# A change to a kernel

A Trainium2 kernel in Tile for eight cores. Each change is traced through the code before it is run; then its result is given, and at the end why.

## The inputs

From the reference program:

~~~python
D_MODEL = 1024
BATCH = 1
SEQ = 1024
DEPTH = 1
CHUNK = 64
POOL_WIDTH = 512
POOL_WINDOWS = (2, 4, 8, 16)
POOL_GROUPS = len(POOL_WINDOWS)
POOL_GROUP_DIM = POOL_WIDTH // POOL_GROUPS
HEAD_DIM = 64
N_Q_HEADS = 8
N_KV_HEADS = 2
GQA_GROUP = N_Q_HEADS // N_KV_HEADS
WINDOW = 128
WINDOW_CHUNKS = WINDOW // CHUNK
ROPE_THETA = 500000.0
ROT_DIM = HEAD_DIM // 4
Q_WIDTH = N_Q_HEADS * HEAD_DIM
KV_WIDTH = N_KV_HEADS * HEAD_DIM
IN_WIDTH = POOL_WIDTH + Q_WIDTH + 2 * KV_WIDTH + 2 * D_MODEL
SPLITS = (POOL_WIDTH,
          POOL_WIDTH + Q_WIDTH,
          POOL_WIDTH + Q_WIDTH + KV_WIDTH,
          POOL_WIDTH + Q_WIDTH + 2 * KV_WIDTH,
          POOL_WIDTH + Q_WIDTH + 2 * KV_WIDTH + D_MODEL)
PEER_HEADS = 8
PEER_QDIM = 256
PEER_HALF = PEER_QDIM // 2
N_KEYS = 128
N_EXPERTS = N_KEYS * N_KEYS
PEER_TOPK = 16
PEER_BLOCK = 128
EPS = 1e-6
kernel_name = "chunk_causal_pool_swa_peer_hybrid"
_drawn_inputs = setup_float32
def setup_float32(seed: int = 0) -> dict:
    key = jax.random.key(0)
    ks = jax.random.split(key, 17)
    f32 = jnp.float32
    n = lambda k, shape: jax.random.normal(k, shape, f32)
    return {
        "x": n(ks[0], (BATCH, SEQ, D_MODEL)),
        "g_mix": 1.0 + 0.02 * n(ks[1], (DEPTH, D_MODEL)),
        "w_in": n(ks[2], (DEPTH, D_MODEL, IN_WIDTH)) * D_MODEL ** -0.5,
        "w_pool_grp": n(ks[3], (DEPTH, POOL_GROUPS, POOL_GROUP_DIM, POOL_GROUP_DIM)) * POOL_GROUP_DIM ** -0.5,
        "pool_scale": 1.0 + 0.02 * n(ks[4], (DEPTH, POOL_WIDTH)),
        "attn_sinks": 0.5 * n(ks[5], (DEPTH, N_Q_HEADS)),
        "w_branch_pool": n(ks[6], (DEPTH, POOL_WIDTH, D_MODEL)) * POOL_WIDTH ** -0.5,
        "w_branch_attn": n(ks[7], (DEPTH, Q_WIDTH, D_MODEL)) * Q_WIDTH ** -0.5,
        "w_out": n(ks[8], (DEPTH, D_MODEL, D_MODEL)) * D_MODEL ** -0.5,
        "g_ffn": 1.0 + 0.02 * n(ks[9], (DEPTH, D_MODEL)),
        "w_peer_q": n(ks[10], (DEPTH, D_MODEL, PEER_HEADS * PEER_QDIM)) * D_MODEL ** -0.5,
        "peer_keys_1": n(ks[11], (DEPTH, N_KEYS, PEER_HALF)) * PEER_HALF ** -0.5,
        "peer_keys_2": n(ks[12], (DEPTH, N_KEYS, PEER_HALF)) * PEER_HALF ** -0.5,
        "expert_down": n(ks[13], (DEPTH, N_EXPERTS, D_MODEL)) * D_MODEL ** -0.5,
        "expert_up": n(ks[14], (DEPTH, N_EXPERTS, D_MODEL)) * PEER_HEADS ** -0.5,
        "g_final": 1.0 + 0.02 * n(ks[15], (D_MODEL,)),
    }
def setup_float32(seed=0):
    import zlib
    import numpy as np
    out = dict(_drawn_inputs(seed))
    spreads = {}
    factors = {'g_mix': 2.83, 'pool_scale': 9.47, 'attn_sinks': 64.0, 'g_final': 23.536, 'g_ffn': 22.391}
    for name, (base, spread) in spreads.items():
        noise = np.random.default_rng([zlib.crc32(name.encode()), seed]).standard_normal(out[name].shape)
        drawn = base * np.exp(spread * noise) if base else spread * noise
        out[name] = __import__('jax').numpy.asarray(drawn.astype(out[name].dtype))
    for name, factor in factors.items():
        out[name] = (out[name] * factor).astype(out[name].dtype)
    return out
def setup_inputs():
    return {k: jnp.asarray(v).astype(jnp.bfloat16) for k, v in setup_float32(0).items()}
~~~

## The kernel

This version passes the check below. Parts that the changes do not touch are left out, as marked.

~~~python
import numpy as np
import ml_dtypes
import concourse.bass as bass
import concourse.tile as tile
from concourse import mybir
BF = mybir.dt.bfloat16
F32 = mybir.dt.float32
I32 = mybir.dt.int32
ACTF = mybir.ActivationFunctionType
ALU = mybir.AluOpType
AX = mybir.AxisListType
CORES = ("core_a", "core_b", "hbm")
GROUPS = [list(range(8))]
CAND = [(0, 1, 16), (1, 2, 8), (2, 3, 5), (3, 4, 4), (4, 5, 3), (5, 8, 2), (8, 16, 1)]
NCAND = sum((a1 - a0) * nb for a0, a1, nb in CAND)
def input_shard_spec():
    return {
        "expert_down": (None, CORES, None),
        "expert_up": (None, CORES, None),
        "w_peer_q": (None, None, CORES),
    }
def _tables():
# ... lines 23 to 46 left out
    sel = np.zeros((128, 2, 32), np.float32)
# ... lines 48 to 59 left out
class _Mem:
    def __init__(self, pool, ranges):
        self.pool = pool
        self.free = [[a * 1024, b * 1024] for a, b in ranges]
    def tile(self, shape, dtype, name, at=None):
        n = int(np.prod(shape[1:])) * (2 if dtype == BF else 4)
        n = (n + 31) // 32 * 32
        if at is None:
            for r in self.free:
                if r[1] - r[0] >= n:
                    off = r[0]
                    r[0] += n
                    break
            else:
                raise ValueError(f"no room for {name}: {n}")
        else:
            off = int(at * 1024)
        return self.pool.tile(shape, dtype, name=name, offset=off)
def kernel(tc, ins, outs):
# ... lines 79 to 91 left out
    sy, ve, sc, pe, gp = nc.sync, nc.vector, nc.scalar, nc.tensor, nc.gpsimd
# ... lines 93 to 98 left out
    with ExitStack() as top:
        cp = top.enter_context(tc.tile_pool(name="const", bufs=1))
        def load(t, src, eng=sy):
            eng.dma_start(out=t, in_=src)
        tps = top.enter_context(tc.tile_pool(name="tps", bufs=2, space=bass.MemoryType.PSUM))
        ps = pps = top.enter_context(tc.tile_pool(name="ps", bufs=3, space=bass.MemoryType.PSUM))
        pb = top.enter_context(tc.tile_pool(name="pb", bufs=3, space=bass.MemoryType.PSUM))
        mp = top.enter_context(tc.tile_pool(name="mem", bufs=1))
        pp = _Mem(mp, [(132, 160)])
        pl = _Mem(mp, [(116, 132), (160, 188)])
        x_own = cp.tile([128, 1024], BF, name="x_own")
        x_win = pp.tile([128, 1024], BF, name="x_win")
        w_qkv = pp.tile([128, 8, 768], BF, name="w_qkv", at=64)
        idb = cp.tile([128, 128], BF, name="idb")
# ... lines 113 to 120 left out
        rope_o = pp.tile([128, 32], F32, name="rope_o")
        rope_w = pp.tile([64, 32], F32, name="rope_w")
        vecs = pp.tile([12, 128], BF, name="vecs")
        load(vecs[0:8], ins["g_mix"][0].rearrange("(k p) -> k p", p=128), gp)
        load(vecs[8:12], ins["pool_scale"][0].rearrange("(k p) -> k p", p=128), gp)
        sk_all = pp.tile([128, 8], BF, name="sk_all")
# ... lines 127 to 129 left out
        maskr = pp.tile([128, 64], BF, name="maskr")
        load(maskr[:], mask_d[bass.ds(pid, 1), :].to_broadcast((128, 64)))
        w_p = pp.tile([128, 8, 512], BF, name="w_p", at=76)
        load(w_p[:], w_in[:, :, 0:512])
        w_gp = pp.tile([128, 8, 1024], BF, name="w_gp", at=32)
        load(w_gp[:], w_in[:, :, 1280:2304])
        w_grp = pl.tile([128, 4, 128], BF, name="w_grp")
        band = pl.tile([128, 4, 128], BF, name="band")
        bandh = pl.tile([64, 4, 128], BF, name="bandh")
# ... lines 139 to 141 left out
        w_ga = pp.tile([128, 8, 1024], BF, name="w_ga", at=48)
        load(w_ga[:], w_in[:, :, 2304:3328])
        w_bp = pp.tile([128, 4, 1024], BF, name="w_bp", at=84)
        load(w_bp[:], ins["w_branch_pool"][0].rearrange("(g d) n -> d g n", g=4))
        w_ba = pp.tile([128, 4, 1024], BF, name="w_ba", at=92)
# ... lines 147 to 149 left out
        w_out = pp.tile([128, 8, 1024], BF, name="w_out", at=100)
# ... lines 151 to 153 left out
        g_ffn = pl.tile([128, 1024], BF, name="g_ffn")
        load(g_ffn[:], ins["g_ffn"][0:1, :].to_broadcast((128, 1024)))
        kb = cp.tile([128, 2, 128], BF, name="kb")
        load(kb[:, 0], ins["peer_keys_1"][0])
        load(kb[:, 1], ins["peer_keys_2"][0])
        wq = pp.tile([128, 8, 256], BF, name="wq", at=0)
        load(wq[:], ins["w_peer_q"][0].rearrange("(k p) n -> p k n", p=128))
        dn = ins["expert_down"][0].rearrange("(e p) d -> p e d", p=128)
        D = [pp.tile([128, 4, 1024], BF, name=f"D{q}", at=32 + 8 * q) for q in range(4)]
        for q in range(2):
            load(D[q][:], dn[:, 4 * q:4 * q + 4])
        cslot = cp.tile([128, NCAND], I32, name="cslot")
        load(cslot[:], cslot_d[:, :])
        sinkt = pp.tile([128, 2, 2, 2], BF, name="sinkt")
# ... lines 168 to 171 left out
        iota_k = cp.tile([128, 128], I32, name="iota_k")
        gp.iota(iota_k[:], pattern=[[1, 128]], base=0, channel_multiplier=0)
        iota_e = cp.tile([128, 128, 16], BF, name="iota_e")
        gp.tensor_copy(iota_e[:], iota_k[:].unsqueeze(2).to_broadcast((128, 128, 16)))
        nhalf = cp.tile([128, 2], F32, name="nhalf")
        gp.memset(nhalf[:], -0.5)
        wu = cp.tile([128, 256], BF, name="wu")
        ve.memset(wu[:], 0.0)
        wu_ps = pb.tile([128, 256], F32, name="wu_ps", tag="pb")
        for _ in range(28):
            pe.matmul(wu_ps[:], lhsT=wu[:, 0:128], rhs=wu[:], start=True, stop=True)
        def rstd(r, ss, p0=0, ss2=None):
            ve.tensor_scalar(out=r, in0=ss, scalar1=1e-6 if ss2 is None else ss2, scalar2=None if ss2 is None else 1e-6,
                             op0=ALU.add, op1=ALU.bypass if ss2 is None else ALU.add)
            gp.tensor_tensor(out=r, in0=r, in1=nhalf[p0:p0 + r.shape[0], 0:r.shape[1]], op=ALU.pow)
        def mean_sq(junk, x, acc):
            sc.activation(junk, x, ACTF.Square, scale=1.0 / 32, accum_out=acc)
        junk = pl.tile([128, 1024], F32, name="junk")
        hT = pp.tile([128, 8, 192], BF, name="hT")
        gT = pp.tile([128, 12], F32, name="gT")
        tpv = tps.tile([128, 8, 128], BF, name="tp", tag="tp")
# ... lines 193 to 195 left out
        tp1 = tps.tile([128, 8, 128], BF, name="tp", tag="tp")
        for k in range(8):
            pe.transpose(tp1[:, k], x_own[:, 128 * k:128 * k + 128], idb[:])
        ve.tensor_tensor(out=hT[:, :, 64:192], in0=tp1[:], in1=gT[:, 0:8].unsqueeze(2).to_broadcast((128, 8, 128)),
                         op=ALU.mult)
        tp2 = tps.tile([128, 8, 128], BF, name="tp", tag="tp")
        for k in range(8):
            pe.transpose(tp2[:, k, 0:64], x_win[0:64, 128 * k:128 * k + 128], idb[0:64, 0:64])
        ve.tensor_tensor(out=hT[:, :, 0:64], in0=tp2[:, :, 0:64],
                         in1=gT[:, 0:8].unsqueeze(2).to_broadcast((128, 8, 64)), op=ALU.mult)
        ssx = pp.tile([128, 2], F32, name="ssx")
        r2 = pp.tile([128, 2], F32, name="r2")
# ... lines 208 to 210 left out
        rh = pp.tile([128, 1], F32, name="rh")
        ve.tensor_scalar(out=rh[:], in0=r2[:, 0:1], scalar1=0.5, scalar2=None, op0=ALU.mult)
        r_o, r_w = r2[:, 0:1], r2[:, 1:2]
        def mm8(ps, lo, hi, w, c0, c1):
            for k in range(8):
                pe.matmul(ps, lhsT=hT[:, k, lo:hi], rhs=w[:, k, c0:c1], start=(k == 0), stop=(k == 7))
        q_ps = pps.tile([128, 512], F32, name="q_ps", tag="ps")
        mm8(q_ps[:], 64, 192, w_qkv, 0, 512)
        kv_ps = pps.tile([128, 512], F32, name="kv_ps", tag="ps")
        mm8(kv_ps[:, 0:256], 64, 192, w_qkv, 512, 768)
        kvw_ps = pps.tile([128, 512], F32, name="kvw_ps", tag="ps")
        mm8(kvw_ps[:, 0:256], 0, 128, w_qkv, 512, 768)
        q_sb = pp.tile([128, 4, 2, 64], BF, name="q_sb")
        k_sb = pp.tile([128, 2, 64], BF, name="k_sb")
        kw_sb = pp.tile([64, 2, 64], BF, name="kw_sb")
        v_own = pp.tile([128, 128], BF, name="v_own")
        v_win = pp.tile([128, 128], BF, name="v_win")
        def rope(ps, nh, n, tab, r, tag):
            a = pl.tile([n, nh, 16], F32, name="ra_" + tag)
            b = pl.tile([n, nh, 16], F32, name="rb_" + tag)
            bc = lambda lo, hi: tab[:, lo:hi].unsqueeze(1).to_broadcast((n, nh, hi - lo))
            for o, i, lo, hi in ((a[:], ps[:, :, 0:16], 0, 16), (b[:, :, 0:8], ps[:, :, 8:16], 16, 24),
                                 (b[:, :, 8:16], ps[:, :, 0:8], 24, 32)):
                ve.scalar_tensor_tensor(out=o, in0=i, scalar=r, in1=bc(lo, hi), op0=ALU.mult, op1=ALU.mult)
            return a, b
# ... lines 236 to 245 left out
        ve.tensor_tensor(out=k_sb[:, :, 0:16], in0=a[:], in1=b[:], op=ALU.add)
        sc.mul(kw_sb[:, :, 16:64], kvw[:, :, 16:64], r_w[0:64])
        a, b = rope(kvw, 2, 64, rope_w[:], r_w[0:64], "kw")
        ve.tensor_tensor(out=kw_sb[:, :, 0:16], in0=a[:], in1=b[:], op=ALU.add)
        sc.mul(v_own[:], kv_ps[:, 128:256], r_o)
        sc.mul(v_win[:], kvw_ps[:, 128:256], r_w)
        qT = pp.tile([128, 2, 4, 64], BF, name="qT")
        kT = pp.tile([128, 192], BF, name="kT")
        tp3 = tps.tile([128, 8, 128], BF, name="tp", tag="tp")
# ... lines 255 to 261 left out
        exps = pp.tile([128, 8, 128], BF, name="exps")
        mx = pp.tile([128, 8], F32, name="mx")
        negm = pp.tile([128, 8], F32, name="negm")
        rs = pp.tile([128, 8], F32, name="rs")
        es = pp.tile([128, 8], F32, name="es")
        rinv = pp.tile([128, 8], F32, name="rinv")
        PT = pp.tile([128, 8, 128], BF, name="PT")
# ... lines 269 to 271 left out
        for g in range(2):
            h4 = slice(4 * g, 4 * g + 4)
            s_ps = pb.tile([128, 2, 2, 128], F32, name="s_ps", tag="pb")
# ... lines 275 to 282 left out
            ve.scalar_tensor_tensor(out=mx[:, h4], in0=mx[:, h4], scalar=0.125, in1=sk8[:, h4], op0=ALU.mult, op1=ALU.max)
            ve.tensor_scalar(out=negm[:, h4], in0=mx[:, h4], scalar1=-1.0, scalar2=None, op0=ALU.mult)
            for bk in range(4 * g, 4 * g + 4):
                sc.activation(exps[:, bk], s_ps[:, bk // 2 % 2, bk % 2], ACTF.Exp, bias=negm[:, bk:bk + 1],
                              scale=0.125, accum_out=rs[:, bk:bk + 1])
            ve.tensor_tensor(out=es[:, h4], in0=sk8[:, h4], in1=mx[:, h4], op=ALU.subtract)
            sc.activation(es[:, h4], es[:, h4], ACTF.Exp)
            ve.tensor_tensor(out=rs[:, h4], in0=rs[:, h4], in1=es[:, h4], op=ALU.add)
            ve.reciprocal(rinv[:, h4], rs[:, h4])
            ve.tensor_tensor(out=exps[:, h4], in0=exps[:, h4], in1=rinv[:, h4].unsqueeze(2).to_broadcast((128, 4, 128)),
                             op=ALU.mult)
        pw_ps = pps.tile([128, 512], F32, name="pw_ps", tag="ps")
        mm8(pw_ps[0:64], 0, 64, w_p, 0, 512)
        p_ps = pps.tile([128, 512], F32, name="p_ps", tag="ps")
        mm8(p_ps[:], 64, 192, w_p, 0, 512)
        p_hi = pp.tile([128, 512], BF, name="p_hi")
        p_lo = pp.tile([128, 512], BF, name="p_lo")
        pw_hi = pp.tile([64, 512], BF, name="pw_hi")
        pw_lo = pp.tile([64, 512], BF, name="pw_lo")
        sc.mul(p_hi[:], p_ps[:], r_o)
        ve.scalar_tensor_tensor(out=p_lo[:], in0=p_ps[:], scalar=r_o, in1=p_hi[:], op0=ALU.mult, op1=ALU.subtract)
        sc.mul(pw_hi[:], pw_ps[0:64], r_w[0:64])
        ve.scalar_tensor_tensor(out=pw_lo[:], in0=pw_ps[0:64], scalar=r_w[0:64], in1=pw_hi[:], op0=ALU.mult,
                                op1=ALU.subtract)
        pl_ps = pb.tile([128, 4, 128], F32, name="pl_ps", tag="pb")
        for g in range(4):
            cs = slice(128 * g, 128 * g + 128)
            pe.matmul(pl_ps[:, g], lhsT=p_hi[:, cs], rhs=band[:, g], start=True, stop=False)
            pe.matmul(pl_ps[:, g], lhsT=p_lo[:, cs], rhs=band[:, g], start=False, stop=False)
            pe.matmul(pl_ps[:, g], lhsT=pw_hi[:, cs], rhs=bandh[:, g], start=False, stop=False)
            pe.matmul(pl_ps[:, g], lhsT=pw_lo[:, cs], rhs=bandh[:, g], start=False, stop=True)
        pl_hi = pp.tile([128, 4, 128], BF, name="pl_hi")
        pl_lo = pp.tile([128, 4, 128], BF, name="pl_lo")
        sc.copy(pl_hi[:], pl_ps[:])
        ve.tensor_tensor(out=pl_lo[:], in0=pl_ps[:], in1=pl_hi[:], op=ALU.subtract)
        yg_ps = pb.tile([128, 4, 128], F32, name="yg_ps", tag="pb")
        for g in range(4):
            pe.matmul(yg_ps[:, g], lhsT=w_grp[:, g], rhs=pl_hi[:, g], start=True, stop=False)
            pe.matmul(yg_ps[:, g], lhsT=w_grp[:, g], rhs=pl_lo[:, g], start=False, stop=True)
        yg = pp.tile([128, 4, 128], F32, name="yg")
        yg_hi = pp.tile([128, 4, 128], BF, name="yg_hi")
        yg_lo = pp.tile([128, 4, 128], BF, name="yg_lo")
        ve.tensor_tensor(out=yg[:], in0=yg_ps[:], in1=psc.unsqueeze(2).to_broadcast((128, 4, 128)), op=ALU.mult)
        sc.copy(yg_hi[:], yg[:])
        ve.tensor_tensor(out=yg_lo[:], in0=yg[:], in1=yg_hi[:], op=ALU.subtract)
        tp4 = tps.tile([128, 8, 128], BF, name="tp", tag="tp")
        for bk in range(8):
            pe.transpose(tp4[:, bk], exps[:, bk], idb[:])
        ve.tensor_copy(PT[:], tp4[:])
        a_ps = pb.tile([128, 4, 128], F32, name="a_ps", tag="pb")
        for c in range(2):
            v = v_win if c == 0 else v_own
            for g in range(2):
                for jp in range(2):
                    pe.matmul(a_ps[64 * g:64 * g + 64, 2 * jp:2 * jp + 2, 64 * c:64 * c + 64],
                              lhsT=v[:, 64 * g:64 * g + 64], rhs=PT[:, 4 * g + 2 * c + jp],
                              start=True, stop=True)
        aT = pp.tile([128, 4, 128], BF, name="aT")
        ve.tensor_copy(aT[:], a_ps[:])
        th = {}
        for nm, w in (("gp", w_gp), ("ga", w_ga)):
            for hf in range(2):
                g_ps = pps.tile([128, 512], F32, name="g_ps", tag="ps")
                mm8(g_ps[:], 64, 192, w, 512 * hf, 512 * hf + 512)
                th[nm, hf] = pl.tile([128, 512], F32, name=f"th_{nm}{hf}")
                sc.activation(th[nm, hf][:], g_ps[:], ACTF.Tanh, scale=rh[:])
        m_sb = pl.tile([128, 1024], BF, name="m_sb")
        mT = pl.tile([128, 8, 128], BF, name="mT")
        for hf in range(2):
            cs = slice(512 * hf, 512 * hf + 512)
            yp_ps = pb.tile([128, 512], F32, name="yp_ps", tag="pb")
            for g in range(4):
                pe.matmul(yp_ps[:], lhsT=yg_hi[:, g], rhs=w_bp[:, g, cs], start=(g == 0), stop=False)
                pe.matmul(yp_ps[:], lhsT=yg_lo[:, g], rhs=w_bp[:, g, cs], start=False, stop=(g == 3))
            ya_ps = pb.tile([128, 512], F32, name="ya_ps", tag="pb")
            for g in range(4):
                pe.matmul(ya_ps[:], lhsT=aT[:, g], rhs=w_ba[:, g, cs], start=(g == 0), stop=(g == 3))
            t0, t1 = th["gp", hf], th["ga", hf]
            ve.scalar_tensor_tensor(out=t1[:], in0=t1[:], scalar=1.0, in1=ya_ps[:], op0=ALU.add, op1=ALU.mult)
            ve.scalar_tensor_tensor(out=t0[:], in0=t0[:], scalar=1.0, in1=yp_ps[:], op0=ALU.add, op1=ALU.mult)
            ve.tensor_tensor(out=m_sb[:, cs], in0=t0[:], in1=t1[:], op=ALU.add)
            tp5 = tps.tile([128, 8, 128], BF, name="tp", tag="tp")
            for k in range(4 * hf, 4 * hf + 4):
                pe.transpose(tp5[:, k], m_sb[:, 128 * k:128 * k + 128], idb[:])
            sc.copy(mT[:, 4 * hf:4 * hf + 4], tp5[:, 4 * hf:4 * hf + 4])
        x1 = cp.tile([128, 1024], F32, name="x1")
        ssf = pl.tile([128, 2], F32, name="ssf")
        r_f = cp.tile([128, 1], F32, name="r_f")
        o_pss = [pps.tile([128, 512], F32, name="o_ps", tag="ps") for _ in range(2)]
# ... lines 372 to 376 left out
        hf32 = pl.tile([128, 1024], F32, name="hf32")
        hb = pl.tile([128, 1024], BF, name="hb")
        h_T = cp.tile([128, 8, 128], BF, name="h_T")
        for hf in range(2):
            cs = slice(512 * hf, 512 * hf + 512)
            ve.scalar_tensor_tensor(out=x1[:, cs], in0=o_pss[hf][:], scalar=0.5, in1=x_own[:, cs], op0=ALU.mult, op1=ALU.add)
            mean_sq(junk[:, cs], x1[:, cs], ssf[:, hf:hf + 1])
            (gp, ve)[hf].tensor_tensor(out=hf32[:, cs], in0=x1[:, cs], in1=g_ffn[:, cs], op=ALU.mult)
        rstd(r_f[:], ssf[:, 0:1], 0, ssf[:, 1:2])
        ve.tensor_scalar(out=hb[:, 0:512], in0=hf32[:, 0:512], scalar1=r_f[:], scalar2=None, op0=ALU.mult)
        sc.mul(hb[:, 512:1024], hf32[:, 512:1024], r_f[:])
        for hf in range(2):
            tp6 = tps.tile([128, 8, 128], BF, name="tp", tag="tp")
            for k in range(4):
                kk = 4 * hf + k
                pe.transpose(tp6[:, k], hb[:, 128 * kk:128 * kk + 128], idb[:])
            (ve.tensor_copy, sc.copy)[hf](h_T[:, 4 * hf:4 * hf + 4], tp6[:, 0:4])
        ep = _Mem(mp, [(184, 189)])
        hA = ep.tile([128, 8, 8, 128], BF, name="hA", at=64)
        GrP = [ep.tile([128, 2, 8, 16, 16], BF, name=f"GrP{g}", at=(80, 88, 132, 140)[g]) for g in range(4)]
        Gr = [GrP[j // 2][:, j % 2] for j in range(8)]
        Yr = [ep.tile([128, 1024], BF, name=f"Yr{j}", at=96 + 2 * j if j < 2 else 144 + 2 * j) for j in range(8)]
        Or = hA[:].rearrange("p r k t -> p r (k t)")
        up_src = ins["expert_up"][0].rearrange("(e p) d -> p e d", p=128)
        cc = top.enter_context(tc.collective(
            replica_groups=GROUPS, sems=27,
            shared_outs=[hA[:]] + [t[:] for t in GrP] + [t[:] for t in Yr]))
        sh, sx, sg, sY, sO = cc.sems[0:4], cc.sems[4], cc.sems[5:13], cc.sems[13:22], cc.sems[22:27]
        for qk in range(4):
            kh = slice(2 * qk, 2 * qk + 2)
            cc.remote_dma_broadcast_einops(hA[:, :, kh], h_T[:, kh], remote_sem=sh[qk], repeat="R p k t -> S p R k t")
        for q in (2, 3):
            gp.tensor_copy(D[q][0:1, 0, 0:8], h_T[0:1, 0, 0:8])
            load(D[q][:], dn[:, 4 * q:4 * q + 4])
        g_fin = cp.tile([128, 1024], BF, name="g_fin")
        sel = cp.tile([128, 2, 32], BF, name="sel")
        load(g_fin[:], ins["g_final"][:].unsqueeze(0).to_broadcast((128, 1024)))
        load(sel[:], sel_d[:, :, :])
        kT2 = ep.tile([128, 2, 128], BF, name="kT2")
        tpk = tps.tile([128, 8, 128], BF, name="tp", tag="tp")
        for i in range(2):
            pe.transpose(tpk[:, i], kb[:, i], idb[:])
        ve.tensor_copy(kT2[:], tpk[:, 0:2])
        PEO = mybir.EngineType.PE
        acts = [ep.tile([128, 4, 8, 128], BF, name=f"act{q}", at=100 + 8 * q) for q in range(4)]
        dTs = {}
        top.enter_context(tc.manual_schedule(engines={PEO}))
        def down_t(e):
            tpd = tps.tile([128, 8, 128], BF, name="tp", tag="tp")
            for k in range(8):
                pe.transpose(tpd[:, k], D[e // 4][:, e % 4, 128 * k:128 * k + 128], idb[:])
            dTs[e] = ep.tile([128, 8, 128], BF, name=f"dT{e}", at=108 + 2 * e if e < 4 else 16 + 2 * (e % 6) if e % 6 < 4 else 172 + 2 * (e % 6))
            (sc.copy if e > 7 or e % 2 else ve.tensor_copy)(dTs[e][:], tpd[:])
        aps = {}
        def down_mm(e, hf, ks=range(8)):
            if ks[0] == 0:
                aps[0] = ps.tile([128, 4, 128], F32, name="ac_ps", tag="ps")
            for k in ks:
                pe.matmul(aps[0][:], lhsT=dTs[e][:, k], rhs=hA[:, 4 * hf:4 * hf + 4, k], start=(k == 0), stop=(k == 7))
            if ks[-1] == 7:
                sc.activation(acts[e // 4][:, e % 4, 4 * hf:4 * hf + 4], aps[0][:], ACTF.Gelu_apprx_tanh)
        AB = {}
        def onehot(j):
            tt = slice(16 * j, 16 * j + 16)
            A = ep.tile([128, 128, 16], BF, name=f"A{j}", at=(160, 24)[j % 2])
            B = ep.tile([128, 128, 16], BF, name=f"B{j}", at=(164, 28)[j % 2])
            bc = lambda i: slots[:, i, tt].unsqueeze(1).to_broadcast((128, 128, 16))
            ve.tensor_tensor(out=B[:], in0=iota_e[:], in1=bc(1), op=ALU.is_equal)
            ve.tensor_tensor(out=A[:], in0=iota_e[:], in1=bc(0), op=ALU.is_equal)
            ve.tensor_tensor(out=A[:], in0=A[:], in1=bc(2), op=ALU.mult)
            AB[j] = A, B, ep.tile([128, 128, 16], BF, name=f"Gs{j}", at=168 + 4 * (j % 2))
        def gmat(j, q):
            A, B, Gs = AB[j]
            g_ps = pb.tile([128, 4, 128], F32, name="gg_ps", tag="pb")
            for t in range(4):
                pe.matmul(g_ps[:, t], lhsT=B[:, :, 4 * q + t], rhs=A[:, :, 4 * q + t], start=True, stop=True)
            (sc.copy if q % 2 else ve.tensor_copy)(Gs[:, :, 4 * q:4 * q + 4].rearrange("p i t -> p t i"), g_ps[:])
            if q == 3:
                cc.remote_dma_broadcast_einops(Gr[j], Gs[:], remote_sem=sg[j], rearrange="R p (S i) t -> S p R i t",
                                               sizes={"i": 16})
        for e in range(8):
            down_t(e)
        sp = ep.tile([128, 16, 128], F32, name="sp", at=124)
        qh = ep.tile([128, 2, 1024], BF, name="qh", at=116)
        ql = ep.tile([128, 2, 1024], BF, name="ql", at=120)
        q_pss = [(ps, pb)[i % 2].tile([128, 512], F32, name="pq_ps", tag=("ps", "pb")[i % 2]) for i in range(4)]
        for kh in range(4):
            cc.wait_inc(sh[kh], 16, acquire=[hA[:, :, 2 * kh:2 * kh + 2]])
            for th_ in range(2):
                for f in range(2):
# ... lines 467 to 469 left out
        for th_ in range(2):
            for f in range(2):
                cs = slice(512 * th_, 512 * th_ + 512)
                sc.copy(qh[:, f, cs], q_pss[2 * th_ + f][:])
                ve.tensor_tensor(out=ql[:, f, cs], in0=q_pss[2 * th_ + f][:], in1=qh[:, f, cs], op=ALU.subtract)
        v16 = ep.tile([128, 16, 16], F32, name="v16")
        def scores(t2):
            s_ps = pb.tile([128, 4, 128], F32, name="ps_ps", tag="pb")
            for i in range(4):
                tk, f = 2 * t2 + i // 2, i % 2
                ts_ = slice(128 * tk, 128 * tk + 128)
                pe.matmul(s_ps[:, i], lhsT=qh[:, f, ts_], rhs=kT2[:, f], start=True, stop=False)
                pe.matmul(s_ps[:, i], lhsT=ql[:, f, ts_], rhs=kT2[:, f], start=False, stop=True)
            for i in range(4):
                ve.scalar_tensor_tensor(
# ... lines 485 to 491 left out
        def select():
            ii = ep.tile([128, 16, 16], I32, name="ii", at=4)
            ve.tensor_scalar(out=ii[:], in0=v16[:].bitcast(I32), scalar1=127, scalar2=None, op0=ALU.bitwise_and)
            i16x = ep.tile([128, 2, 16, 8, 16], BF, name="i16x", at=116)
            iv = ii[:].rearrange("p (h f) a -> p f a h", f=2)
            for f in range(2):
                gp.tensor_copy(i16x[:, f], iv[:, f].unsqueeze(3).to_broadcast((128, 16, 8, 16)))
            cand = ep.tile([128, 8, NCAND], F32, name="cand", at=5)
            vv = v16[:].rearrange("p (h f) a -> p f h a", f=2)
            k0 = 0
            for a0, a1, nb in CAND:
# ... lines 503 to 505 left out
                i1 = vv[:, 1, :, 0:nb].unsqueeze(2).to_broadcast((128, 8, na, nb))
                ve.tensor_tensor(out=o, in0=i0, in1=i1, op=ALU.add)
                k0 += na * nb
            ve.scalar_tensor_tensor(
                out=cand[:].bitcast(I32), in0=cand[:].bitcast(I32), scalar=-256,
                in1=cslot[:].unsqueeze(1).to_broadcast((128, 8, NCAND)), op0=ALU.bitwise_and, op1=ALU.bitwise_or)
            t16 = ep.tile([128, 8, 16], F32, name="t16")
            for h in range(8):
                ve.max(out=t16[:, h, 0:8], in_=cand[:, h])
                ve.match_replace(out=cand[:, h], in_to_replace=t16[:, h, 0:8], in_values=cand[:, h], imm_value=-3e38)
                ve.max(out=t16[:, h, 8:16], in_=cand[:, h])
            gt = ep.tile([128, 8, 16], F32, name="gt", at=7.5)
            ve.tensor_tensor(out=gt[:], in0=t16[:], in1=t16[:, :, 0:1].to_broadcast((128, 8, 16)), op=ALU.subtract)
            sc.activation(gt[:], gt[:], ACTF.Exp)
            ab_i = ep.tile([128, 2, 128], I32, name="ab_i", at=6.625)
            ab = ep.tile([128, 2, 128], BF, name="ab")
            tf = t16[:].rearrange("p h k -> p (h k)").bitcast(I32)
            ve.tensor_scalar(out=ab_i[:, 0], in0=tf, scalar1=4, scalar2=15, op0=ALU.logical_shift_right, op1=ALU.bitwise_and)
            ve.tensor_scalar(out=ab_i[:, 1], in0=tf, scalar1=15, scalar2=None, op0=ALU.bitwise_and)
            ve.tensor_copy(ab[:], ab_i[:])
            iota_a = ep.tile([128, 16, 128], BF, name="iota_a", at=176)
            gp.tensor_copy(iota_a[:], iota_k[:, 0:16].unsqueeze(2).to_broadcast((128, 16, 128)))
            eq = res["eq"] = ep.tile([128, 2, 16, 128], BF, name="eq", at=160)
            for f in range(2):
                ve.tensor_tensor(out=eq[:, f], in0=ab[:, f].unsqueeze(1).to_broadcast((128, 16, 128)),
                                 in1=iota_a[:], op=ALU.is_equal)
            ve.tensor_tensor(out=eq[:], in0=eq[:], in1=i16x[:].rearrange("p f a h k -> p f a (h k)"), op=ALU.mult)
            for n in (8, 4, 2, 1):
                ve.tensor_tensor(out=eq[:, :, 0:n], in0=eq[:, :, 0:n], in1=eq[:, :, n:2 * n], op=ALU.add)
            gs = ep.tile([128, 8], F32, name="gs")
            gb = res["gb"] = ep.tile([128, 128], BF, name="gb")
            ve.tensor_reduce(out=gs[:], in_=gt[:], op=ALU.add, axis=AX.X)
            ve.reciprocal(gs[:], gs[:])
            ve.tensor_tensor(out=gb[:].rearrange("p (h k) -> p h k", k=16), in0=gt[:],
                             in1=gs[:].unsqueeze(2).to_broadcast((128, 8, 16)), op=ALU.mult)
        scores(0)
        scores(1)
        up = [ep.tile([128, 4, 1024], BF, name=f"up{q}", at=8 * q) for q in range(2)]
        def load_up(q):
            load(up[q][:], up_src[:, 4 * q:4 * q + 4])
        load_up(1)
        for e in range(16):
            j = e - 7
            for hf in range(2):
                for kk in range(2):
                    down_mm(e, hf, range(4 * kk, 4 * kk + 4))
                    if 0 <= j < 8:
                        gmat(j, 2 * hf + kk)
                    if hf == 0 and kk == 1:
                        if 4 <= e < 12:
                            down_t(e + 4)
                if e == 0:
# ... lines 558 to 560 left out
            if e == 5:
                eq, gb = res["eq"], res["gb"]
                tps1 = tps.tile([128, 8, 128], BF, name="tp", tag="tp")
                pe.transpose(tps1[:, 0], eq[:, 0, 0], idb[:])
                pe.transpose(tps1[:, 1], eq[:, 1, 0], idb[:])
                pe.transpose(tps1[:, 2], gb[:], idb[:])
                mine = ep.tile([128, 3, 128], BF, name="mine")
                ve.tensor_copy(mine[:], tps1[:, 0:3])
                slots = Yr[7][:, 0:384].rearrange("p (i t) -> p i t", i=3)
                cc.remote_dma_broadcast_einops(Yr[7][:, 0:384], mine[:].rearrange("p i t -> p (i t)"), remote_sem=sx,
                                               rearrange="R (S a) n -> S (R a) n", sizes={"a": 16})
                cc.wait_inc(sx, 16, acquire=[Yr[7][:, 0:384]])
                load_up(0)
                onehot(0)
                onehot(1)
            if 0 <= j < 6:
                onehot(j + 2)
            if e == 11:
                up.append(ep.tile([128, 4, 1024], BF, name="up2", at=48))
                load_up(2)
        up.append(ep.tile([128, 4, 1024], BF, name="up3", at=24))
        load_up(3)
        Wt, Yt = {}, {}
        def weight(j):
            cc.wait_inc(sg[j], 16, acquire=[Gr[j]])
            W = Wt[j] = ep.tile([128, 16, 8, 16], BF, name=f"W{j}", at=32 + 4 * (j % 2))
            for q in range(4):
                es_ = slice(4 * q, 4 * q + 4)
                ve.tensor_tensor(out=W[:, es_], in0=acts[q][:, :, :, 16 * j:16 * j + 16],
                                 in1=Gr[j][:, :, es_].rearrange("p r i t -> p i r t"), op=ALU.mult)
        def up_mm(j, hf, es=range(16)):
            if hf == 0:
                Yt[j] = ep.tile([128, 1024], BF, name=f"Y{j}", at=40 + 2 * (j % 2))
            cs = slice(512 * hf, 512 * hf + 512)
            if es[0] == 0:
                yps[0] = ps.tile([128, 512], F32, name="y_ps", tag="ps")
            for e in es:
                pe.matmul(yps[0][:], lhsT=Wt[j][:, e].rearrange("p r t -> p (r t)"), rhs=up[e // 4][:, e % 4, cs],
                          start=(e == 0), stop=(e == 15))
            if es[-1] != 15:
                return
            if j == 7 and hf == 1:
                sc.copy(Yt[j][:, 512:768], yps[0][:, 0:256])
                ve.tensor_copy(Yt[j][:, 768:1024], yps[0][:, 256:512])
            else:
                sc.copy(Yt[j][:, cs], yps[0][:])
            if j == 7 and hf == 0:
                xh, xl = ep.tile([128, 1024], BF, name="xh", at=160), ep.tile([128, 1024], BF, name="xl", at=162)
                sc.copy(xh[:], x1[:])
                gp.tensor_tensor(out=xl[:], in0=x1[:], in1=xh[:], op=ALU.subtract)
                fin["x"] = xh, xl
            if j == 7:
                cc.remote_dma_broadcast_einops(Yr[j][:, cs], Yt[j][:, cs], remote_sem=sY[7 + hf],
                                               rearrange="R (S a) n -> S (R a) n", sizes={"a": 16})
            elif hf == 1:
                cc.remote_dma_broadcast_einops(Yr[j][:], Yt[j][:], remote_sem=sY[j], rearrange="R (S a) n -> S (R a) n",
                                               sizes={"a": 16})
        yps, fin = [None], {}
        def finish(g, js):
            rows = slice(32 * g, 32 * g + 32)
            key = js[-1]
            xo = ep.tile([128, 1024], F32, name=f"xo{key}", at=44 if key != 7 else 164)
            ob = ep.tile([128, 1024], BF, name=f"ob{key}", at=176 + 2 * (key // 2 % 2) if key != 7 else 168)
            ss = cp.tile([128, 3], F32, name="ss", tag="ss")
            fin[key] = xo, ob, ss
            f_pss = []
            for hf in range(2):
                cs = slice(512 * hf, 512 * hf + 512)
                f_ps = pb.tile([128, 512], F32, name="fi_ps", tag="pb")
                f_pss.append(f_ps)
                if key == 7:
                    for i in range(2):
                        pe.matmul(f_ps[rows], lhsT=idb[:, rows], rhs=fin["x"][i][:, cs], start=(i == 0), stop=False)
            for hf in range(2):
                cs = slice(512 * hf, 512 * hf + 512)
                f_ps = f_pss[hf]
                for jj in js:
                    if jj == 7:
                        cc.wait_inc(sY[jj + hf], 16, acquire=[Yr[jj][:, cs]])
                    elif hf == 0:
                        cc.wait_inc(sY[jj], 16, acquire=[Yr[jj][:]])
                    pe.matmul(f_ps[rows], lhsT=sel[:, jj % 2], rhs=Yr[jj][:, cs], start=(jj == js[0] and jj != 7),
                              stop=(jj == js[-1]))
                if key == 7:
                    src = f_ps[rows]
                else:
                    ve.tensor_tensor(out=xo[rows, cs], in0=f_ps[rows], in1=x1[rows, cs], op=ALU.add)
                    src = xo[rows, cs]
                mean_sq(ob[rows, cs], src, ss[rows, hf:hf + 1])
                ve.tensor_tensor(out=xo[rows, cs], in0=src, in1=g_fin[rows, cs], op=ALU.mult)
        def scale(g, js):
            rows = slice(32 * g, 32 * g + 32)
            key = js[-1]
            xo, ob, ss = fin[key]
            rstd(ss[rows, 2:3], ss[rows, 0:1], 32 * g, ss[rows, 1:2])
            ve.tensor_scalar(out=ob[rows, 0:512], in0=xo[rows, 0:512], scalar1=ss[rows, 2:3], scalar2=None, op0=ALU.mult)
            sc.mul(ob[rows, 512:1024], xo[rows, 512:1024], ss[rows, 2:3])
            ar = slice(16 * js[0], 16 * js[-1] + 16)
            cc.remote_dma_broadcast_einops(Or[ar], ob[ar], remote_sem=sO[(1, 3, 5, 6, 7).index(key)],
                                           repeat="R p n -> S p R n")
        out_v = out[:, :].rearrange("(r a) n -> a r n", r=8)
        def store(js):
            ar = slice(16 * js[0], 16 * js[-1] + 16)
            cc.wait_inc(sO[(1, 3, 5, 6, 7).index(js[-1])], 16, acquire=[Or[ar]])
            load(out_v[ar], Or[ar])
        top.enter_context(tc.manual_schedule(engines={PEO, mybir.EngineType.DVE}))
        weight(0)
        for j in range(8):
            if j < 7:
                weight(j + 1)
            up_mm(j, 0)
            if j >= 2 and j % 2 == 0:
                finish(j // 2 - 1, (j - 2, j - 1))
                scale(j // 2 - 1, (j - 2, j - 1))
            if j == 7:
                finish(3, (6,))
            up_mm(j, 1)
            if j >= 3 and j % 2 == 1:
                store((j - 3, j - 2))
        scale(3, (6,))
        store((6,))
        finish(3, (7,))
        scale(3, (7,))
        store((7,))
~~~

## The check

Each version is built for the chip and then run in the instruction-level simulator with its race detector on. The run must end, and the outputs must be finite and agree with the reference within bounds. A version can fail by a data race, a semaphore race, a deadlock, NaN or inf, wrong values, a read of memory that it has not written, or a refusal by the build. The simulator fills memory that was never written with NaN and refuses most reads of bytes that still belong to an earlier tile. Tile gives a tile its slot at its first write; tiles of one tag take their slots in the order in which the code first writes them, while other ready work may be reordered; a deadlock over slots is found when the kernel is built. The race detector takes semaphore waits and drains, with what follows from them, as order. Queue order serves between TensorE's matmuls and transposes, except in the row-tile case below; on another engine it does not order a compute instruction's write after an earlier compute instruction's read, whatever the distance. It also counts as data races, when nothing orders them, two engines on one PSUM bank and 32-partition quadrant, reads included; two matmuls from different row tiles of one tiling mode into one bank and quadrant; and two Pool instructions in which different Q7 cores both read or both write the same 16 partitions, the cores being counted from each operand's start partition. A wait on an engine's compute instruction covers its earlier compute instructions. Most reads of SBUF or PSUM bytes last written under another tensor's name are refused, padding included.

## Change 1, to the kernel above

~~~diff
--- before.py
+++ after.py
@@ -420,13 +420,14 @@
         PEO = mybir.EngineType.PE
         acts = [ep.tile([128, 4, 8, 128], BF, name=f"act{q}", at=100 + 8 * q) for q in range(4)]
         dTs = {}
-        top.enter_context(tc.manual_schedule(engines={PEO}))
+        top.enter_context(tc.manual_schedule(engines={PEO, mybir.EngineType.DVE}))
         def down_t(e):
-            tpd = tps.tile([128, 8, 128], BF, name="tp", tag="tp")
+            pool, tag = (tps, "tp") if e > 7 or e % 2 == 0 else (pb, "pb")
+            tpd = pool.tile([128, 8, 128], BF, name="tp", tag=tag)
             for k in range(8):
                 pe.transpose(tpd[:, k], D[e // 4][:, e % 4, 128 * k:128 * k + 128], idb[:])
             dTs[e] = ep.tile([128, 8, 128], BF, name=f"dT{e}", at=108 + 2 * e if e < 4 else 16 + 2 * (e % 6) if e % 6 < 4 else 172 + 2 * (e % 6))
-            (sc.copy if e > 7 or e % 2 else ve.tensor_copy)(dTs[e][:], tpd[:])
+            (sc.copy if e > 7 or e % 3 == 1 else ve.tensor_copy)(dTs[e][:], tpd[:])
         aps = {}
         def down_mm(e, hf, ks=range(8)):
             if ks[0] == 0:
@@ -436,15 +437,18 @@
             if ks[-1] == 7:
                 sc.activation(acts[e // 4][:, e % 4, 4 * hf:4 * hf + 4], aps[0][:], ACTF.Gelu_apprx_tanh)
         AB = {}
-        def onehot(j):
+        def onehot(j, step):
             tt = slice(16 * j, 16 * j + 16)
-            A = ep.tile([128, 128, 16], BF, name=f"A{j}", at=(160, 24)[j % 2])
-            B = ep.tile([128, 128, 16], BF, name=f"B{j}", at=(164, 28)[j % 2])
             bc = lambda i: slots[:, i, tt].unsqueeze(1).to_broadcast((128, 128, 16))
-            ve.tensor_tensor(out=B[:], in0=iota_e[:], in1=bc(1), op=ALU.is_equal)
-            ve.tensor_tensor(out=A[:], in0=iota_e[:], in1=bc(0), op=ALU.is_equal)
-            ve.tensor_tensor(out=A[:], in0=A[:], in1=bc(2), op=ALU.mult)
-            AB[j] = A, B, ep.tile([128, 128, 16], BF, name=f"Gs{j}", at=168 + 4 * (j % 2))
+            if step == 0:
+                AB[j] = [ep.tile([128, 128, 16], BF, name=f"{n}{j}", at=a[j % 2])
+                         for n, a in (("A", (160, 24)), ("B", (164, 28)), ("Gs", (168, 172)))]
+            A, B, _ = AB[j]
+            if step == 0:
+                ve.tensor_tensor(out=A[:], in0=iota_e[:], in1=bc(0), op=ALU.is_equal)
+                gp.tensor_tensor(out=A[:], in0=A[:], in1=bc(2), op=ALU.mult)
+            else:
+                ve.tensor_tensor(out=B[:], in0=iota_e[:], in1=bc(1), op=ALU.is_equal)
         def gmat(j, q):
             A, B, Gs = AB[j]
             g_ps = pb.tile([128, 4, 128], F32, name="gg_ps", tag="pb")
@@ -514,7 +518,7 @@
                 ve.max(out=t16[:, h, 0:8], in_=cand[:, h])
                 ve.match_replace(out=cand[:, h], in_to_replace=t16[:, h, 0:8], in_values=cand[:, h], imm_value=-3e38)
                 ve.max(out=t16[:, h, 8:16], in_=cand[:, h])
-            gt = ep.tile([128, 8, 16], F32, name="gt", at=7.5)
+            gt = ep.tile([128, 8, 16], F32, name="gt", at=3)
             ve.tensor_tensor(out=gt[:], in0=t16[:], in1=t16[:, :, 0:1].to_broadcast((128, 8, 16)), op=ALU.subtract)
             sc.activation(gt[:], gt[:], ACTF.Exp)
             ab_i = ep.tile([128, 2, 128], I32, name="ab_i", at=6.625)
@@ -551,6 +555,8 @@
                     down_mm(e, hf, range(4 * kk, 4 * kk + 4))
                     if 0 <= j < 8:
                         gmat(j, 2 * hf + kk)
+                    if 0 <= j < 7 and kk == 0:
+                        onehot(j + 1, hf)
                     if hf == 0 and kk == 1:
                         if 4 <= e < 12:
                             down_t(e + 4)
@@ -571,10 +577,8 @@
                                                rearrange="R (S a) n -> S (R a) n", sizes={"a": 16})
                 cc.wait_inc(sx, 16, acquire=[Yr[7][:, 0:384]])
                 load_up(0)
-                onehot(0)
-                onehot(1)
-            if 0 <= j < 6:
-                onehot(j + 2)
+                onehot(0, 0)
+                onehot(0, 1)
             if e == 11:
                 up.append(ep.tile([128, 4, 1024], BF, name="up2", at=48))
                 load_up(2)
@@ -599,11 +603,7 @@
                           start=(e == 0), stop=(e == 15))
             if es[-1] != 15:
                 return
-            if j == 7 and hf == 1:
-                sc.copy(Yt[j][:, 512:768], yps[0][:, 0:256])
-                ve.tensor_copy(Yt[j][:, 768:1024], yps[0][:, 256:512])
-            else:
-                sc.copy(Yt[j][:, cs], yps[0][:])
+            sc.copy(Yt[j][:, cs], yps[0][:])
             if j == 7 and hf == 0:
                 xh, xl = ep.tile([128, 1024], BF, name="xh", at=160), ep.tile([128, 1024], BF, name="xl", at=162)
                 sc.copy(xh[:], x1[:])
@@ -619,42 +619,61 @@
         def finish(g, js):
             rows = slice(32 * g, 32 * g + 32)
             key = js[-1]
-            xo = ep.tile([128, 1024], F32, name=f"xo{key}", at=44 if key != 7 else 164)
-            ob = ep.tile([128, 1024], BF, name=f"ob{key}", at=176 + 2 * (key // 2 % 2) if key != 7 else 168)
-            ss = cp.tile([128, 3], F32, name="ss", tag="ss")
-            fin[key] = xo, ob, ss
+            xo = ep.tile([128, 1024], F32, name=f"xo{key}", at=44)
+            xg = ep.tile([128, 1024], F32, name=f"xg{key}", at=164)
+            ob = ep.tile([128, 1024], BF, name=f"ob{key}", at=176 + 2 * (key % 4 // 2) if key != 7 else 168)
+            ss = cp.tile([128, 3], F32, name="ss", tag="ss", bufs=2)
+            fin[key] = xg, ob, ss
             f_pss = []
             for hf in range(2):
                 cs = slice(512 * hf, 512 * hf + 512)
-                f_ps = pb.tile([128, 512], F32, name="fi_ps", tag="pb")
-                f_pss.append(f_ps)
-                if key == 7:
-                    for i in range(2):
-                        pe.matmul(f_ps[rows], lhsT=idb[:, rows], rhs=fin["x"][i][:, cs], start=(i == 0), stop=False)
+                f_pss.append(pb.tile([128, 512], F32, name="fi_ps", tag="pb"))
+                for jj in js:
+                    if hf == 0:
+                        cc.wait_inc(sY[jj], 16, acquire=[Yr[jj][:]])
+                    pe.matmul(f_pss[hf][rows], lhsT=sel[:, jj % 2], rhs=Yr[jj][:, cs], start=(jj == js[0]),
+                              stop=(jj == js[-1]))
+                ve.tensor_tensor(out=xo[rows, cs], in0=f_pss[hf][rows], in1=x1[rows, cs], op=ALU.add)
             for hf in range(2):
                 cs = slice(512 * hf, 512 * hf + 512)
-                f_ps = f_pss[hf]
-                for jj in js:
-                    if jj == 7:
-                        cc.wait_inc(sY[jj + hf], 16, acquire=[Yr[jj][:, cs]])
-                    elif hf == 0:
-                        cc.wait_inc(sY[jj], 16, acquire=[Yr[jj][:]])
-                    pe.matmul(f_ps[rows], lhsT=sel[:, jj % 2], rhs=Yr[jj][:, cs], start=(jj == js[0] and jj != 7),
-                              stop=(jj == js[-1]))
-                if key == 7:
-                    src = f_ps[rows]
-                else:
-                    ve.tensor_tensor(out=xo[rows, cs], in0=f_ps[rows], in1=x1[rows, cs], op=ALU.add)
-                    src = xo[rows, cs]
-                mean_sq(ob[rows, cs], src, ss[rows, hf:hf + 1])
-                ve.tensor_tensor(out=xo[rows, cs], in0=src, in1=g_fin[rows, cs], op=ALU.mult)
+                mean_sq(ob[rows, cs], xo[rows, cs], ss[rows, hf:hf + 1])
+                ve.tensor_tensor(out=xg[rows, cs], in0=xo[rows, cs], in1=g_fin[rows, cs], op=ALU.mult)
+        def finish7():
+            rows = slice(96, 128)
+            xg = ep.tile([128, 1024], F32, name="xg7", at=168)
+            ob = ep.tile([128, 1024], BF, name="ob7", at=172)
+            ss = cp.tile([128, 3], F32, name="ss7")
+            ss4 = cp.tile([128, 3], F32, name="ss74")
+            fin[7] = xg, ob, ss
+            parts = [(0, 512), (512, 768), (768, 1024)]
+            f_pss = []
+            for i, (c0, c1) in enumerate(parts):
+                f_ps = (pb if i else ps).tile([128, 512], F32, name="fi_ps", tag="pb" if i else "ps")
+                f_pss.append(f_ps)
+                for n in range(2):
+                    pe.matmul(f_ps[rows, 0:c1 - c0], lhsT=idb[:, rows], rhs=fin["x"][n][:, c0:c1], start=(n == 0), stop=False)
+            for i, (c0, c1) in enumerate(parts):
+                if i < 2:
+                    cc.wait_inc(sY[7 + i], 16, acquire=[Yr[7][:, 512 * i:512 * i + 512]])
+                f = f_pss[i][rows, 0:c1 - c0]
+                pe.matmul(f, lhsT=sel[:, 1], rhs=Yr[7][:, c0:c1], start=False, stop=True)
+            for i in (0, 2, 1):
+                c0, c1 = parts[i]
+                f = f_pss[i][rows, 0:c1 - c0]
+                if i < 2:
+                    mean_sq(ob[rows, c0:c1], f, ss4[rows, i:i + 1])
+                ve.tensor_tensor(out=xg[rows, c0:c1], in0=f, in1=g_fin[rows, c0:c1], op=ALU.mult)
+                if i == 2:
+                    mean_sq(ob[rows, c0:c1], f, ss4[rows, i:i + 1])
+            ve.tensor_tensor(out=ss[rows, 0:1], in0=ss4[rows, 0:1], in1=ss4[rows, 1:2], op=ALU.add)
+            fin["ss2"] = ss4[rows, 2:3]
         def scale(g, js):
             rows = slice(32 * g, 32 * g + 32)
             key = js[-1]
-            xo, ob, ss = fin[key]
-            rstd(ss[rows, 2:3], ss[rows, 0:1], 32 * g, ss[rows, 1:2])
-            ve.tensor_scalar(out=ob[rows, 0:512], in0=xo[rows, 0:512], scalar1=ss[rows, 2:3], scalar2=None, op0=ALU.mult)
-            sc.mul(ob[rows, 512:1024], xo[rows, 512:1024], ss[rows, 2:3])
+            xg, ob, ss = fin[key]
+            rstd(ss[rows, 2:3], ss[rows, 0:1], 32 * g, ss[rows, 1:2] if key != 7 else fin["ss2"])
+            ve.tensor_scalar(out=ob[rows, 0:576], in0=xg[rows, 0:576], scalar1=ss[rows, 2:3], scalar2=None, op0=ALU.mult)
+            sc.mul(ob[rows, 576:1024], xg[rows, 576:1024], ss[rows, 2:3])
             ar = slice(16 * js[0], 16 * js[-1] + 16)
             cc.remote_dma_broadcast_einops(Or[ar], ob[ar], remote_sem=sO[(1, 3, 5, 6, 7).index(key)],
                                            repeat="R p n -> S p R n")
@@ -663,7 +682,6 @@
             ar = slice(16 * js[0], 16 * js[-1] + 16)
             cc.wait_inc(sO[(1, 3, 5, 6, 7).index(js[-1])], 16, acquire=[Or[ar]])
             load(out_v[ar], Or[ar])
-        top.enter_context(tc.manual_schedule(engines={PEO, mybir.EngineType.DVE}))
         weight(0)
         for j in range(8):
             if j < 7:
@@ -674,11 +692,11 @@
                 scale(j // 2 - 1, (j - 2, j - 1))
             if j == 7:
                 finish(3, (6,))
+                scale(3, (6,))
             up_mm(j, 1)
             if j >= 3 and j % 2 == 1:
                 store((j - 3, j - 2))
-        scale(3, (6,))
         store((6,))
-        finish(3, (7,))
+        finish7()
         scale(3, (7,))
         store((7,))
~~~

### Trace

1. Hunks in order.
 - The DVE manual schedule now opens before `down_t` instead of before `weight(0)`.
 - `down_t`: odd e below 8 transposes into tag `pb`; the copy goes to ACT when `e % 3 == 1`.
 - `onehot(j, step)`: A and B in two steps, the A product on Pool.
 - `gt` moves from 7.5 to 3 KiB.
 - The loop calls `onehot(j + 1, hf)` after gmat at kk 0; at e == 5 only `onehot(0, ...)` is called.
 - `up_mm(7, 1)`: one ACT copy.
 - `finish`: new `xg` at 164, `ss` with two buffers; `finish7` is new, with three PSUM parts and tiles at 168 and 172.
 - `scale`: split at 576, three-part sum for key 7; `scale(3, (6,))` moves before `up_mm(7, 1)`.

2. DVE in program order from `down_t`. Could a DVE tile need a slot whose last reader comes later on DVE? In `select`, `ab_i` takes 2·128·4 = 1024 B at 6.625, so 6.625 to 7.625. The old `gt` took 512 B at 7.5 to 8.0, overlapping `ab_i`, and `gt` is read by `tensor_reduce` after `ab_i` is written. In strict DVE order that would be a cycle. `at=3` puts `gt` at 3.0 to 3.5, so that cycle is gone.

3. Neighbours of the new `gt`. `wq` covers 0 to 4 KiB and feeds the query projection, whose results `qh`/`ql` take before `scores`. `gt` is written after `t16`, thus after them. `ii` is 4 to 5; NCAND = 16+8+5+4+3+6+8 = 50, so `cand` is 1600 B at 5 to 6.5625. No two meet. `up0` (0 to 8) loads at e == 5, after `gb` has been transposed. Closed by the order of `select` and `load_up(0)`.

4. Other DVE cycles in `select`: `i16x` (116 to 124) is written by Pool once the `qh`/`ql` matmuls end; `eq` (160 to 168) and `iota_a` (176 to 180) are read only by later DVE or PE work. `gt` exp on ACT depends on an earlier DVE subtract. Printed lines show no backward edge. Some of `scores` and `select`, and where `select` is called, are left out; nothing is assumed of them.

5. `down_t` PSUM. `[128, 8, 128]` BF is 2048 B, one bank; tags stay at 2+3+3 = 8 banks. For e = 0..7, `tp` gets 0, 2, 4, 6 and `pb` gets 1, 3, 5, 7. e = 7 reuses the bank of e = 1, freed by an ACT copy. `q_pss` then takes two `ps` and two `pb`, after copies 3 and 5. DVE copies 0, 2, 3, 5, 6 follow PE's order, so no PE/DVE cycle. Do transposes leave bad written-bits in `pb`? The Trainium skill's PSUM page says a 2-byte transpose overwrites and clears the bank's bits; each later `pb` group opens with `start=True`. All eight slices are written before the whole-tile copy.

6. dT slots: e = 0..3 at 108 to 116; 4, 5 at 180, 182; 6, 7 at 16, 18; 8, 9 at 20, 22; 10, 11 at 180, 182. Unchanged; the writer alone changes engine.

7. `onehot`, first trip. At e = 5, A0 at 160 and B0 at 164 follow the transposes of `eq`. DVE writes A0, Pool multiplies in place, DVE writes B0. Every operand is SBUF, so the bar on Pool in PSUM is not met. Is Pool's read of `slots` ordered after `wait_inc(sx, ...)`? Its A input is written by a DVE instruction that itself reads `slots` after the acquire, so the order follows.

8. Middle trip. At e = 7 (j = 0), DVE evacuates gmat(0,0), writes A1 at 24, evacuates gmat(0,2), writes B1 at 28. At e = 8, gmat(1,0) has both. A2 goes to 160 after gmat(0,3) ended at e = 7. Last: e = 13 builds A7 and B7, used at e = 14; at j = 7 the guard `j < 7` stops. Gs alternates 168/172, each after the earlier same-parity send. `Gs` is created before its first write and after all uses of its predecessor. The list unpacks to three.

9. Does a remote write to `Yr7` overtake Pool's new `slots` read? Y7 on any core needs Gr7 from this core, so gmat(7), so A7 and B7, so both reads. Ordered through data and `sg[7]`.

10. `finish`, keys 1, 3, 5, 6. `xo` 44 to 48; Y is 40 to 44, W 32 to 40. `xg` 164 to 168 replaces B6, last used at e = 13. `xg3` waits for scale of key 1, earlier in the code; key 6 likewise for key 5. `key % 4 // 2` gives 0, 1, 0, 1: 176, 178, 176, 178, as before. `xo` is read by ACT and DVE before the next key. `ss` columns 0 and 1 are written by ACT before `rstd`, and rows match.

11. `finish7` memory. `xh`, `xl` fill 160 to 164; `xg7` 168 to 172 was Gs6; `ob7` 172 to 174 was Gs7. Both sends are earlier and tracked. `xg6` at 164 is apart. Growth in the const pool is three 32-byte slots.

12. `finish7` PSUM. Part 0 is in `ps`, parts 1 and 2 in `pb`: separate banks, so each `start=True` clears only its own. The identity matmuls add xh and xl to rows 96..127, then `sel[:, 1]` adds Yr7. The wait at i = 1 acquires columns 512:1024, covering part 2's 768:1024. Part 2 runs DVE then ACT, parts 0 and 1 ACT then DVE; Tile's same-bank dependency separates them, and DVE order f0, f2, f1 has no cycle with ACT.

13. Sum of squares: `ss[0:1]` = parts 0 + 1; `rstd` adds `ss4` column 2 as a pointer scalar, then 1e-6. All three are written, at partition 96, with `nhalf[96:128]`. Each DVE op has at most one PSUM input. Split 576: DVE 0:576, ACT 576:1024, all 1024 columns covered.

14. Moved `scale(3, (6,))`: it needs only `sY[6]`, sent after `up_mm(6, 1)`, so cores do not wait in a ring. Its remote write into hA is safe, since every Y0 required all acts, hence all hA reads. `store((6,))` still waits on `sO[3]`. `up_mm(7, 1)`'s single copy precedes the send on `sY[8]`.

15. Weighing: no printed line shows a fault. The riskiest new access is `gt` under strict DVE order, closed by `at=3`; next is Pool's A product, closed by the DVE-to-Pool-to-PE chain. The unseen parts of `scores` under DVE order leave some risk of a slot deadlock. The forecast is a pass.

Verdict before the run: it passes the check (chance of passing: 77 in 100).

### Result

The version passed the check.

## Why change 1 passed

A near version deadlocked:

~~~text
concourse.bass_interp.DeadlockException: Deadlock detected!
Tile up2_1422 (needed by I-1423, InstDMACopy from kernel.py::102) is waiting for a slot of tag 'offset=49152 bytes=8192 bufs=1 align_bytes=32' of pool 'mem' (bufs=1); all of that tag's slots are held by D2_165.
Tile ab_i_924 (needed by I-926, InstTensorScalarPtr from kernel.py::527) is waiting for a slot of tag 'offset=6784 bytes=1024 bufs=1 align_bytes=32' of pool 'mem' (bufs=1); live tiles on the bytes of that tag's free slots: gt_921.
If the tiles on a line above must be live at the same time, raise bufs= for their tag or give some of them another tag.
[cut]
~~~

From that version to this one:

~~~diff
--- before.py
+++ after.py
@@ -519,5 +519,5 @@
                 ve.match_replace(out=cand[:, h], in_to_replace=t16[:, h, 0:8], in_values=cand[:, h], imm_value=-3e38)
                 ve.max(out=t16[:, h, 8:16], in_=cand[:, h])
-            gt = ep.tile([128, 8, 16], F32, name="gt", at=7.5)
+            gt = ep.tile([128, 8, 16], F32, name="gt", at=3)
             ve.tensor_tensor(out=gt[:], in0=t16[:], in1=t16[:, :, 0:1].to_broadcast((128, 8, 16)), op=ALU.subtract)
             sc.activation(gt[:], gt[:], ACTF.Exp)
~~~

The riskiest place is `select()` once `EngineType.DVE` joins the manual schedule before `down_t`, so DVE keeps program order there. `ab_i` is `[128, 2, 128]` I32 at 6.625: bytes 6784 to 7808, as the message's offset and size say. With `at=7.5`, `gt` holds bytes 7680 to 8192, so 128 bytes overlap. `gt` is last read on DVE by the `gb` multiply, behind the `ab_i` write. That write waits for `gt` to be released, while the release waits for reads queued behind the write. The message says so: `ab_i_924` waits, live tile `gt_921`.

With `at=3`, `gt` holds 3072 to 3584, clear of `ii`, `cand` and `ab_i`; the query weights `wq`, once there, are finished.

The `up2_1422` line is likely downstream: PE, also in program order, stops at the e == 5 transposes of `eq`, before `down_t(10)` and `down_t(11)` finish reading D2.

The original kernel has the same overlap. There DVE was outside the manual schedule in `select`, so the scheduler was free to place the `gt` reads first.

The rule, that a tile gets its bytes only after the earlier holder's last access, fits the message.

On a chip. No chip run of this version is shown, and a pass in the simulator leaves that open.

The trace in hindsight. The forecast was right. Step 2 decided it: it found the old `gt` at 7.5 to 8.0 overlapping `ab_i` at 6.625 to 7.625, with `tensor_reduce` later on DVE, the very pair in the near version's message. Step 3 rested partly on left-out lines for the reads of `wq`. The doubt in step 15, a slot deadlock hidden in the unprinted parts of `scores`, is settled for this build by the pass. Step 2 did not say why the original kernel escaped: DVE was not yet in program order there.

To carry over. When a change puts another engine under program order, check each pair of tiles sharing bytes at fixed offsets: the earlier tile's last read must not come behind the later tile's first write on that engine.
